# A change to a kernel

A Trainium2 kernel in Tile. Each change is traced through the code before it is run; then its result is given, and at the end why.

## The inputs

From the reference program:

~~~python
D_MODEL = 1024
BATCH = 1
SEQ = 512
DEPTH = 1
DEC_BATCH = 1
DEC_SEQ = 1024
PAST_LEN = 128
N_FOURIER_GROUPS = 4
FOURIER_GROUP_DIM = 128
FOURIER_WIDTH = N_FOURIER_GROUPS * FOURIER_GROUP_DIM
N_RET_HEADS = 8
RET_QK_DIM = 64
RET_V_DIM = 128
RET_QK_WIDTH = N_RET_HEADS * RET_QK_DIM
RET_V_WIDTH = N_RET_HEADS * RET_V_DIM
CHUNK = 128
ROPE_THETA = 10000.0
D_FF = 2816
CONV_WIDTH = 3
NORM_EPS = 1e-6
GN_EPS = 1e-5
IN_SPLITS = [FOURIER_WIDTH, RET_QK_WIDTH, RET_QK_WIDTH, RET_V_WIDTH, RET_V_WIDTH, D_MODEL, D_MODEL]
IN_WIDTH = sum(IN_SPLITS)
kernel_name = "hybrid_fnet_retention_convglu_encoder"
_drawn_inputs = setup_inputs
def setup_inputs(seed: int = 0) -> dict:
    key = jax.random.key(seed)
    ks = jax.random.split(key, 16)
    f32 = jnp.float32
    gamma0 = 1.0 - 2.0 ** (-5.0 - np.arange(N_RET_HEADS, dtype=np.float32))
    logit0 = jnp.asarray(np.log(gamma0 / (1.0 - gamma0)).astype(np.float32))
    decay_logit = logit0[None, None, :] + 0.05 * jax.random.normal(ks[7], (DEPTH, 2, N_RET_HEADS), f32)
    return {
        "x_prompt": jax.random.normal(ks[0], (BATCH, SEQ, D_MODEL), f32),
        "x_sample": jax.random.normal(ks[1], (DEC_BATCH, DEC_SEQ, D_MODEL), f32),
        "norm1_g": 1.0 + 0.02 * jax.random.normal(ks[2], (DEPTH, D_MODEL), f32),
        "w_in": jax.random.normal(ks[3], (DEPTH, D_MODEL, IN_WIDTH), f32) * D_MODEL ** -0.5,
        "w_four_proj": jax.random.normal(ks[4], (DEPTH, FOURIER_WIDTH, D_MODEL), f32) * FOURIER_WIDTH ** -0.5,
        "w_ret_proj": jax.random.normal(ks[5], (DEPTH, RET_V_WIDTH, D_MODEL), f32) * RET_V_WIDTH ** -0.5,
        "w_out": jax.random.normal(ks[6], (DEPTH, D_MODEL, D_MODEL), f32) * D_MODEL ** -0.5,
        "ret_decay_logit": decay_logit,
        "norm2_g": 1.0 + 0.02 * jax.random.normal(ks[8], (DEPTH, D_MODEL), f32),
        "w_up": jax.random.normal(ks[9], (DEPTH, D_MODEL, 2 * D_FF), f32) * D_MODEL ** -0.5,
        "conv_w": jax.random.normal(ks[10], (DEPTH, CONV_WIDTH, D_FF), f32) * CONV_WIDTH ** -0.5,
        "conv_b": 0.01 * jax.random.normal(ks[11], (DEPTH, D_FF), f32),
        "w_down": jax.random.normal(ks[12], (DEPTH, D_FF, D_MODEL), f32) * D_FF ** -0.5,
        "final_norm_g": 1.0 + 0.02 * jax.random.normal(ks[13], (D_MODEL,), f32),
    }
def setup_inputs(seed=0):
    import zlib
    import numpy as np
    out = dict(_drawn_inputs(seed))
    spreads = {}
    factors = {'norm1_g': 3.409, 'norm2_g': 4.077, 'conv_b': 23.395, 'final_norm_g': 7.509}
    for name, (base, spread) in spreads.items():
        noise = np.random.default_rng([zlib.crc32(name.encode()), seed]).standard_normal(out[name].shape)
        drawn = base * np.exp(spread * noise) if base else spread * noise
        out[name] = __import__('jax').numpy.asarray(drawn.astype(out[name].dtype))
    for name, factor in factors.items():
        out[name] = (out[name] * factor).astype(out[name].dtype)
    return out
~~~

## The kernel

This version passes the check below.

~~~python
from contextlib import ExitStack
import numpy as np
import concourse.bass as bass
from concourse import mybir
F32 = mybir.dt.float32
F32R = mybir.dt.float32r
AF = mybir.ActivationFunctionType
ALU = mybir.AluOpType
PSUM = bass.MemoryType.PSUM
DRAM = bass.MemoryType.DRAM
P = 128
KD = 8
TC = 512
FF = 22
HEADS = 8
EPS = 1e-6
GN_EPS = 1e-5
LOG2E = 1.4426950408889634
SEQS = ((0, 4, 0, 1), (4, 8, 1, 2))
SL_F, SL_GA, SL_GRET, SL_QKV, SL_GB = 0, 4, 12, 20, 36
SL_RP, SL_WO, SL_UP, SL_DN = 44, 52, 60, 104
N_SLABS = 126
C_ID, C_CS, C_POS, C_SEL, C_END = 0, 128, 256, 260, 388
R_A1, R_A2, R_COS, R_SIN, R_END = 0, 128, 256, 512, 1024
V_G1, V_G2, V_GF, V_CW, V_CB, V_DL, V_END = 0, 8, 16, 24, 90, 112, 128
def emit(ctx, tc, x, wsl, wfour, tab, cst, rcst, vec, out):
    nc = tc.nc
    const = ctx.enter_context(tc.tile_pool(name="const", bufs=1))
    dram = ctx.enter_context(tc.tile_pool(name="spill", bufs=1, space=DRAM))
    upool = ctx.enter_context(tc.tile_pool(name="u", bufs=24))
    psp = ctx.enter_context(tc.tile_pool(name="ps", bufs=8, space=PSUM))
    def bank(cols=512):
        t = psp.tile([P, 512], F32, name="bank", tag="bank")
        return t if cols == 512 else t[:, :cols]
    cs = const.tile([P, C_END], F32, name="cs")
    vc = const.tile([P, V_END], F32, name="vc")
    ones = const.tile([P, 1], F32, name="ones")
    nc.gpsimd.memset(ones, 1.0)
    mhalf = const.tile([P, 8], F32, name="mhalf")
    nc.gpsimd.memset(mhalf, -0.5)
    two = const.tile([P, 1], F32, name="two")
    nc.gpsimd.memset(two, 2.0)
    ident = cs[:, C_ID:C_ID + P]
    nc.sync.dma_start(vc, vec)
    def spill(name):
        return dram.tile([P, TC], F32, name=name, tag=name)
    ma_d = [[spill(f"ma{n}_{t}") for t in range(3)] for n in range(KD)]
    sb_d = [[spill(f"sb{n}_{t}") for t in range(3)] for n in range(KD)]
    og_d = [[spill(f"og{n}_{t}") for t in range(3)] for n in range(KD)]
    x2_d = [[spill(f"xx{n}_{t}") for t in range(3)] for n in range(KD)]
    def utile(kind, dtype=F32R):
        return upool.tile([P, TC], dtype, name=kind, tag=kind)
    def split(h, l, src):
        nc.scalar.copy(h, src)
        nc.vector.tensor_tensor(l, src, h.bitcast(F32), op=ALU.subtract)
    state = {}
    def tmp(name):
        pool, tag, bufs = state["tmp"]
        return pool.tile([P, TC], F32, name=name, tag=tag, bufs=bufs)
    def slab(src, cols=1024):
        pool = state["w"]
        r = pool.tile([P, 1032], F32, name="wr", tag="wr", bufs=2)
        l = pool.tile([P, 1032], F32R, name="wl", tag="wl", bufs=state["nw"])
        h = pool.tile([P, 1032], F32R, name="wh", tag="wh", bufs=state["nw"])
        nc.sync.dma_start(r[:, :cols], src)
        split(h[:, :cols], l[:, :cols], r[:, :cols])
        return h, l
    def wslab(i):
        return slab(wsl[i])
    def mm3(o, lh, ll, rh, rl, first, last):
        nc.tensor.matmul(o, lh, rh, start=first, stop=False)
        nc.tensor.matmul(o, ll, rh, start=False, stop=False)
        nc.tensor.matmul(o, lh, rl, start=False, stop=last)
    def proj_steps(ps, w, act):
        for k in range(KD):
            c = slice(k * P, (k + 1) * P)
            mm3(ps, w[0][:, c], w[1][:, c], act[0][k], act[1][k], k == 0, k == KD - 1)
            if k in (2, 5):
                yield
    def proj(w, act):
        ps = bank()
        for _ in proj_steps(ps, w, act):
            pass
        return ps
    def rstd_cols(acc):
        ps = bank(4)
        for c in range(4):
            nc.tensor.matmul(ps[:, c:c + 1], acc[:, c * P:(c + 1) * P], ones, start=True, stop=True)
        v = const.tile([P, 4], F32, name="nv", tag="nv", bufs=1)
        r = const.tile([P, 4], F32, name="nr", tag="nr", bufs=9)
        nc.vector.tensor_scalar(v, ps, 1.0 / 1024.0, EPS, op0=ALU.mult, op1=ALU.add)
        nc.gpsimd.tensor_tensor(r, v, mhalf[:, 0:4], op=ALU.pow)
        return r
    def rstd_rows(r):
        ps = bank()
        for c in range(4):
            nc.tensor.matmul(ps[:, c * P:(c + 1) * P], r[:, c:c + 1].broadcast_to([P, P]), ident,
                             start=True, stop=True)
        return ps
    class SumSq:
        def __init__(self, first=None):
            self.acc, self.first = None, first
        def add(self, src):
            sq = self.first if self.acc is None and self.first is not None else tmp("sq")
            nc.scalar.activation(sq, src, AF.Square)
            if self.acc is None:
                self.acc = sq
            else:
                nc.vector.tensor_tensor(self.acc, self.acc, sq, op=ALU.add)
    bctx = ExitStack()
    rc = bctx.enter_context(tc.tile_pool(name="rc", bufs=1, reuse_waits="tile"))
    state.update(w=bctx.enter_context(tc.tile_pool(name="wB", bufs=1, reuse_waits="tile")), nw=5)
    fctx = ExitStack()
    pqp = fctx.enter_context(tc.tile_pool(name="pq", bufs=1, side="right", reuse_waits="tile"))
    f1ctx = ExitStack()
    fp = f1ctx.enter_context(tc.tile_pool(name="f1", bufs=13, side="right", reuse_waits="tile"))
    state["tmp"] = fp, "f2", 13
    u = [None] * 3
    rcol, rrow = [None] * 3, [None] * 3
    class Prep:
        def __init__(self, t):
            self.t = t
            self.ss = SumSq(rc.tile([P, R_END], F32, name="rs", tag="rs")[:, :TC] if t == 0 else None)
            self.xs = []
            u[t] = ([], [])
        def load(self, k):
            xs = tmp("xs") if self.t == 2 else utile(("uh", "ul")[self.t], F32)
            nc.sync.dma_start(xs, x[self.t, k])
            g = vc[:, V_G1 + k:V_G1 + k + 1]
            h, l = utile("uh"), utile("ul")
            nc.scalar.activation(h, xs, AF.Identity, scale=g)
            nc.vector.scalar_tensor_tensor(l, xs, g, h.bitcast(F32), op0=ALU.mult, op1=ALU.subtract)
            u[self.t][0].append(h)
            u[self.t][1].append(l)
            self.xs.append(xs)
        def square(self):
            self.ss.add(self.xs.pop(0))
        def both(self):
            for k in range(KD):
                self.load(k)
                self.square()
        def cols(self):
            rcol[self.t] = rstd_cols(self.ss.acc)
        def rows(self):
            ps = rstd_rows(rcol[self.t])
            rrow[self.t] = rc.tile([P, TC], F32, name=f"rrow{self.t}")
            nc.scalar.copy(rrow[self.t], ps)
    def f_slab(pr, kk):
        return wslab(SL_F + 2 * pr + kk)
    def f_mm(ps, g, t, k):
        c = slice((k % 4) * 256 + g % 2 * P, (k % 4) * 256 + (g % 2 + 1) * P)
        w = wf[g // 2][k // 4]
        mm3(ps, w[0][:, c], w[1][:, c], u[t][0][k], u[t][1][k], k == 0, k == KD - 1)
    ft = {}
    def f_evac(t, g, ps):
        ft[t, g] = fp.tile([P, TC], F32, name="ft", tag="f2")
        nc.scalar.copy(ft[t, g], ps)
    def f_proj(t, g):
        ps = bank()
        for k in range(KD):
            f_mm(ps, g, t, k)
        f_evac(t, g, ps)
    pq = {}
    z64 = [[fp.tile([P, n, 4], F32R, name=f"z64{i}{n}", bufs=1) for i in range(2)] for _, n, _, _ in SEQS]
    def channel_dft(si, pr):
        c0, ncs, t0, nt = SEQS[si]
        zt = []
        for c2 in range(ncs // 2):
            ps = bank()
            zh = fp.tile([P, 512], F32R, name="zh", tag="f2")
            zl = fp.tile([P, 512], F32R, name="zl", tag="f2")
            for j in range(2):
                c = 2 * c2 + j
                b = slice(j * 256, (j + 1) * 256)
                o = ps[:, b].rearrange("p (q g j) -> p q g j", q=2, g=2)
                for gi in range(2):
                    src = ft[t0 + c // 4, 2 * pr + gi]
                    nc.tensor.matmul(o[:, :, gi], src[:, (c % 4) * P:(c % 4 + 1) * P],
                                     cs[:, C_CS:C_CS + P], start=True, stop=True)
                r = rcol[t0 + c // 4][:, c % 4:c % 4 + 1]
                nc.scalar.activation(zh[:, b], ps[:, b], AF.Identity, scale=r)
                nc.vector.scalar_tensor_tensor(zl[:, b], ps[:, b], r, zh.bitcast(F32)[:, b],
                                               op0=ALU.mult, op1=ALU.subtract)
            for z, zz in ((zh, z64[si][0]), (zl, z64[si][1])):
                nc.vector.tensor_copy(zz[:, 2 * c2:2 * c2 + 2, 2 * pr:2 * pr + 2],
                                      z.bitcast(F32).rearrange("p (c q x) -> p c q x", c=2, q=2)[:, :, 1, 0:128:64])
            zt.append((zh, zl))
        return zt
    def sequence_dft(si, zts):
        c0, ncs, t0, nt = SEQS[si]
        spans = nt
        acc = {pr: [[bank(258) for _ in range(spans)] for _ in range(2)] for pr in zts}
        acc64 = [bank(258) for _ in range(spans)] if 1 in zts else []
        per = 4 // (2 * spans)
        for c in range(ncs):
            if c % per == 0:
                th, tl = slab(tab[si * 2 + c // per], 1032)
            b = (c % 2) * 256
            for pr, zt in zts.items():
                zh, zl = zt[c // 2]
                for q in range(2):
                    for s in range(spans):
                        col = ((c % per) * 2 * spans + q * spans + s) * 258
                        m = slice(b + q * P, b + (q + 1) * P)
                        args = (th[:, col:col + 258], tl[:, col:col + 258], c == 0, c == ncs - 1)
                        mm3(acc[pr][q][s], zh[:, m], zl[:, m], *args)
                        if q == 0 and pr == 1:
                            mm3(acc64[s][0:4], z64[si][0][:, c], z64[si][1][:, c], *args)
        w = spans * 258
        for pr in zts:
            for q in range(2):
                h = pqp.tile([P, w], F32R, name=f"pq{si}{pr}{q}h")
                l = pqp.tile([P, w], F32R, name=f"pq{si}{pr}{q}l")
                for s in range(spans):
                    m = slice(s * 258, (s + 1) * 258)
                    split(h[:, m], l[:, m], acc[pr][q][s])
                pq[si, pr, q] = h, l
        if not acc64:
            return
        m64 = fp.tile([P, 516], F32, name="m64", tag="m64", bufs=1)
        n64 = pqp.tile([P, w], F32R, name=f"n64{si}")
        for s in range(spans):
            nc.scalar.copy(m64[0:4, s * 258:(s + 1) * 258], acc64[s][0:4])
        for s in range(spans):
            m = slice(s * 258, (s + 1) * 258)
            ps = bank(258)
            nc.tensor.matmul(ps, cs[0:4, C_SEL:C_SEL + P], m64[0:4, m], start=True, stop=True)
            nc.scalar.copy(n64[:, m], ps)
            nc.vector.tensor_tensor(n64[32:64, m], ps[32:64], n64.bitcast(F32)[32:64, m], op=ALU.subtract)
        pq[si, 64] = n64
    preps = [Prep(0)]
    preps[0].load(0)
    wf = [[f_slab(0, 0)], [f_slab(1, 0)]]
    for k in range(1, KD):
        preps[0].load(k)
    for pr in range(2):
        wf[pr].append(f_slab(pr, 1))
    for k in range(KD):
        preps[0].square()
    nc.sync.dma_start(cs, cst)
    fps = [bank() for _ in range(4)]
    for k in range(KD):
        for g in range(4):
            f_mm(fps[g], g, 0, k)
    preps[0].cols()
    for g in range(4):
        f_evac(0, g, fps[g])
    preps.append(Prep(1))
    preps[1].both()
    f_proj(1, 0)
    z00 = channel_dft(0, 0)
    f_proj(1, 1)
    z01 = channel_dft(0, 1)
    preps[1].cols()
    preps.append(Prep(2))
    preps[2].both()
    sequence_dft(0, {0: z00, 1: z01})
    f_proj(2, 0)
    f_proj(2, 1)
    preps[2].cols()
    rs = rc.tile([P, R_END], F32, name="rs", tag="rs")
    nc.sync.dma_start(rs, rcst)
    def small(name, cols=16):
        return rc.tile([P, cols], F32, name=name)
    dl = vc[:, V_DL:V_DL + 16]
    a = const.tile([P, 16], F32, name="nv", tag="nv", bufs=1)
    e, z, z2, pl, l2 = (small(n) for n in ("de", "dz", "dz2", "dp", "dl2"))
    nc.vector.scalar_tensor_tensor(a, dl, -1.0, dl, op0=ALU.mult, op1=ALU.max)
    nc.vector.tensor_scalar(a, a, -LOG2E, None, op0=ALU.mult)
    nc.gpsimd.tensor_tensor(e, two.broadcast_to([P, 16]), a, op=ALU.pow)
    nc.vector.tensor_scalar(z, e, 2.0, None, op0=ALU.add)
    nc.vector.reciprocal(z2, z)
    nc.vector.tensor_tensor(z, e, z2, op=ALU.mult)
    nc.vector.tensor_tensor(z2, z, z, op=ALU.mult)
    nc.vector.tensor_scalar(pl, z2, 2.0 / 19.0, None, op0=ALU.mult)
    for m in (17, 15, 13, 11, 9, 7, 5, 3):
        nc.vector.scalar_tensor_tensor(pl, pl, 2.0 / m, z2, op0=ALU.add, op1=ALU.mult)
    nc.vector.scalar_tensor_tensor(pl, pl, 2.0, z, op0=ALU.add, op1=ALU.mult)
    nc.vector.tensor_scalar(z, dl, 0.0, None, op0=ALU.min)
    nc.vector.tensor_tensor(z, z, pl, op=ALU.subtract)
    nc.vector.tensor_scalar(l2, z, LOG2E, None, op0=ALU.mult)
    ex = rc.tile([P, 2, 2, 8], F32, name="ex")
    for which in range(2):
        for d in range(2):
            col = C_POS + 2 * which + d
            nc.vector.tensor_scalar(ex[:, which, d], l2[:, 8 * d:8 * d + 8], cs[:, col:col + 1], None, op0=ALU.mult)
    qk_dec = rc.tile([P, 2, 2, 8], F32, name="qk_dec")
    nc.gpsimd.tensor_tensor(qk_dec.rearrange("p a b c -> p (a b c)"), two.broadcast_to([P, 32]),
                            ex.rearrange("p a b c -> p (a b c)"), op=ALU.pow)
    nc.vector.tensor_scalar(qk_dec[:, 0], qk_dec[:, 0], 0.125, None, op0=ALU.mult)
    gx = small("gx", 8)
    nc.vector.tensor_scalar(gx[0:64], l2[0:64, 0:8], 128.0, None, op0=ALU.mult)
    nc.vector.tensor_scalar(gx[64:128], l2[64:128, 8:16], 128.0, None, op0=ALU.mult)
    g128 = small("g128", 8)
    nc.gpsimd.tensor_tensor(g128, two.broadcast_to([P, 8]), gx, op=ALU.pow)
    decD, decT = {}, {}
    def decay_d(hp):
        D = rc.tile([P, 2, P], F32, name="D", tag="D", bufs=4)
        for i in range(2):
            h = 2 * hp + i
            nc.vector.tensor_scalar(D[:, i], rs[:, R_A1:R_A1 + P], l2[:, h:h + 1], None, op0=ALU.mult)
            nc.vector.scalar_tensor_tensor(D[:, i], rs[:, R_A2:R_A2 + P], l2[:, 8 + h:9 + h], D[:, i],
                                           op0=ALU.mult, op1=ALU.add)
        D = D.rearrange("p h n -> p (h n)")
        decD[hp] = D
        for q in range(4):
            m = slice(64 * q, 64 * (q + 1))
            nc.gpsimd.tensor_tensor(D[:, m], two.broadcast_to([P, 64]), D[:, m], op=ALU.pow)
    def decay_t(hp):
        TD = rc.tile([P, 2, P], F32, name="TD", tag="TD", bufs=2)
        ps = bank(256)
        for i in range(2):
            h = 2 * hp + i
            nc.vector.tensor_copy(TD[:, i].rearrange("p (d j) -> p d j", d=2),
                                  qk_dec[:, 0, :, h].unsqueeze(2).broadcast_to([P, 2, 64]))
            nc.tensor.transpose(ps[:, i * P:(i + 1) * P], TD[:, i], ident)
        decT[hp] = TD.rearrange("p h n -> p (h n)")
        nc.vector.tensor_copy(decT[hp], ps)
    for hp in range(4):
        decay_d(hp)
    z10 = channel_dft(1, 0)
    for g in (2, 3):
        for t in (1, 2):
            f_proj(t, g)
    sequence_dft(1, {0: z10})
    sequence_dft(1, {1: channel_dft(1, 1)})
    for q in preps:
        q.rows()
    f1ctx.close()
    def gate(pool, tag, ps, t):
        sg = pool.tile([P, TC], F32, name="sg", tag=tag)
        nc.vector.tensor_tensor(sg, ps, rrow[t], op=ALU.mult)
        nc.scalar.activation(sg, sg, AF.Sigmoid)
        return sg
    f2ctx = ExitStack()
    f2 = f2ctx.enter_context(tc.tile_pool(name="f2", bufs=2, side="right", reuse_waits="tile"))
    for n in range(KD):
        wp = state["w"]
        ra = wp.tile([P, 1032], F32, name="wr", tag="wr", bufs=2)
        rb = f2.tile([P, 512], F32, name="rb", tag="rb")
        wl = wp.tile([P, 1032], F32R, name="wl", tag="wl", bufs=state["nw"])
        wh = wp.tile([P, 1032], F32R, name="wh", tag="wh", bufs=state["nw"])
        nc.sync.dma_start(ra[:, :640], wfour[n, :, 0:640])
        nc.sync.dma_start(rb[:, :512], wfour[n, :, 640:1152])
        nc.vector.tensor_tensor(ra[:, 0:256], ra[:, 0:256], rb[:, 0:256], op=ALU.add)
        nc.vector.tensor_tensor(ra[:, 256:512], ra[:, 256:512], rb[:, 256:512], op=ALU.subtract)
        split(wh[:, :640], wl[:, :640], ra[:, :640])
        nc.vector.tensor_copy(wh[64:96, 512:640], wl[64:96, 512:640])
        br = f2.tile([P, 3 * TC], F32, name="br", tag="br")
        for si, (c0, ncs, t0, nt) in enumerate(SEQS):
            S = nt * TC
            b = br[:, t0 * TC:t0 * TC + S]
            for s in range(nt):
                m = slice(s * 258, (s + 1) * 258)
                pe, po = bank(258), bank(258)
                for q, ps in ((0, pe), (1, po)):
                    for pr in range(2):
                        c = slice((2 * q + pr) * P, (2 * q + pr + 1) * P)
                        h, l = pq[si, pr, q]
                        mm3(ps, wh[:, c], wl[:, c], h[:, m], l[:, m], pr == 0, q == 1 and pr == 1)
                    if q == 0:
                        nc.tensor.matmul(ps, wh[:, 512:640], pq[si, 64][:, m], start=False, stop=True)
                ob = f2.tile([P, 258], F32, name="ob", tag="ob")
                nc.scalar.copy(ob, po)
                lo = s * 258
                hi = min(lo + 258, S // 2 + 1)
                nc.vector.tensor_tensor(b[:, lo:hi], pe[:, :hi - lo], ob[:, :hi - lo], op=ALU.add)
                rl, rh = max(lo, 1), min(hi, S // 2)
                nc.vector.tensor_tensor(b[:, S - rl:S - rh:-1], pe[:, rl - lo:rh - lo], ob[:, rl - lo:rh - lo],
                                        op=ALU.subtract)
        wga = wslab(SL_GA + n)
        for t in range(3):
            sg = gate(f2, "sga", proj(wga, u[t]), t)
            nc.vector.tensor_tensor(sg, sg, br[:, t * TC:(t + 1) * TC], op=ALU.mult)
            nc.sync.dma_start(ma_d[n][t], sg)
    f2ctx.close()
    fctx.close()
    sides = []
    def drive(main):
        for _ in main:
            for sd in list(sides):
                if next(sd, sides) is sides:
                    sides.remove(sd)
    rctx = ExitStack()
    rp = rctx.enter_context(tc.tile_pool(name="ret", bufs=2, side="right", reuse_waits="tile"))
    qbds = []
    for i in range(2):
        qbd = rp.tile([P, 2, P], F32, name=f"qbd{i}", tag=f"qbd{i}", bufs=1)
        nc.gpsimd.memset(qbd, 0.0)
        qbds.append(qbd)
    turn = [0]
    class Seq:
        def __init__(self, hp, si):
            self.hp, self.si = hp, si
            self.S, self.qd, self.os = {}, {}, {}
            self.st = None
        def s_tile(self, c):
            if c not in self.S:
                self.S[c] = rp.tile([P, 256], F32, name="S", tag="S", bufs=8)
            return self.S[c]
    def ret_chunk(sq, c, ps):
        hp = sq.hp
        c0, ncs, t0, nt = SEQS[sq.si]
        S = sq.S
        pr = rp.tile([P, 512], F32, name="pr", tag="pr")
        nc.scalar.activation(pr, ps, AF.Identity, scale=rcol[t0 + c // 4][:, c % 4:c % 4 + 1])
        v = pr[:, 256:512]
        t1 = rp.tile([P, 4, 2, 32], F32, name="t1", tag="t1")
        t2 = rp.tile([P, 4, 2, 32], F32, name="t2", tag="t2", bufs=1)
        cos = rs[:, R_COS + 32 * c:R_COS + 32 * (c + 1)]
        sin = rs[:, R_SIN + 64 * c:R_SIN + 64 * (c + 1)].rearrange("p (s j) -> p s j", s=2)
        nc.vector.tensor_tensor(t1.rearrange("p a s j -> p (a s) j"),
                                pr[:, 0:256].rearrange("p (a j) -> p a j", j=32),
                                cos.unsqueeze(1).broadcast_to([P, 8, 32]), op=ALU.mult)
        nc.vector.tensor_tensor(t2, pr[:, 0:256].rearrange("p (a s j) -> p a s j", s=2, j=32)[:, :, ::-1, :],
                                sin.unsqueeze(1).broadcast_to([P, 4, 2, 32]), op=ALU.mult)
        r = rp.tile([P, 384], F32, name="r", tag="r")
        t1f, t2f = (q.rearrange("p a s j -> p a (s j)") for q in (t1, t2))
        nc.vector.tensor_tensor(r[:, 0:256].rearrange("p (h d j) -> p h d j", h=2, d=2),
                                t1f[:, 0:2].unsqueeze(2).broadcast_to([P, 2, 2, 64]),
                                t2f[:, 0:2].unsqueeze(2).broadcast_to([P, 2, 2, 64]), op=ALU.add)
        rk = r[:, 256:384].rearrange("p (h j) -> p h j", h=2)
        nc.vector.tensor_tensor(rk, t1f[:, 2:4], t2f[:, 2:4], op=ALU.add)
        kd = rp.tile([P, 2, 2, 64], F32, name="kd", tag="kd")
        nc.gpsimd.tensor_tensor(kd, rk.unsqueeze(2).broadcast_to([P, 2, 2, 64]),
                                qk_dec[:, 1, :, 2 * hp:2 * hp + 2].rearrange("p d h -> p h d")
                                .unsqueeze(3).broadcast_to([P, 2, 2, 64]), op=ALU.mult)
        yield
        yield
        tp = bank(384)
        for i in (2, 0, 1):
            nc.tensor.transpose(tp[:, i * P:(i + 1) * P], r[:, i * P:(i + 1) * P], ident)
        kT = rp.tile([P, P], F32, name="kT", tag="kT")
        nc.scalar.copy(kT, tp[:, 256:384])
        qbd = qbds[turn[0] % 2]
        turn[0] += 1
        nc.scalar.copy(qbd[0:64, 0], tp[0:64, 0:P])
        nc.vector.tensor_copy(qbd[64:128, 1], tp[64:128, P:2 * P])
        qd = sq.qd[c] = rp.tile([P, 256], F32, name="qd", tag="qd", bufs=9)
        nc.vector.tensor_tensor(qd, tp[:, 0:256], decT[hp], op=ALU.mult)
        yield
        sp = bank(256)
        nc.tensor.matmul(sp, kT, qbd.rearrange("p h n -> p (h n)"), start=True, stop=True)
        sT = rp.tile([P, 256], F32, name="sT", tag="sT")
        nc.vector.scalar_tensor_tensor(sT, sp, 0.125, decD[hp], op0=ALU.mult, op1=ALU.mult)
        yield
        kvp = bank()
        for i in range(2):
            m = slice(i * P, (i + 1) * P)
            nc.tensor.matmul(kvp[:, 256 + i * P:256 + (i + 1) * P], kd[:, i].rearrange("p d j -> p (d j)"),
                             v[:, m], start=True, stop=True)
        for i in range(2):
            m = slice(i * P, (i + 1) * P)
            nc.tensor.matmul(kvp[:, m], sT[:, m], v[:, m], start=True, stop=True)
        if c == 0:
            nc.gpsimd.memset(sq.s_tile(0)[0:64], 0.0)
        if c + 1 < ncs:
            nxt = sq.s_tile(c + 1)
            if c == 0:
                nc.scalar.copy(nxt[0:64], kvp[0:64, 256:512])
            else:
                for i in range(2):
                    m = slice(i * P, (i + 1) * P)
                    nc.vector.scalar_tensor_tensor(nxt[0:64, m], S[c][0:64, m],
                                                   g128[0:64, 2 * hp + i:2 * hp + i + 1],
                                                   kvp[0:64, 256 + i * P:256 + (i + 1) * P],
                                                   op0=ALU.mult, op1=ALU.add)
        else:
            nc.gpsimd.memset(S[c][64:128], 0.0)
        if c > 0:
            nc.scalar.copy(S[c - 1][64:128], kvp[64:128, 256:512])
        sq.os[c] = rp.tile([P, 256], F32, name="o", tag="o", bufs=12)
        nc.scalar.copy(sq.os[c], kvp[:, 0:256])
        if c == ncs - 1:
            sides.append(ret_states(sq))
    def ret_states(sq):
        hp = sq.hp
        c0, ncs, t0, nt = SEQS[sq.si]
        S, qd, os = sq.S, sq.qd, sq.os
        for c in range(ncs - 2, 0, -1):
            for i in range(2):
                m = slice(i * P, (i + 1) * P)
                nc.vector.scalar_tensor_tensor(S[c - 1][64:128, m], S[c][64:128, m],
                                               g128[64:128, 2 * hp + i:2 * hp + i + 1],
                                               S[c - 1][64:128, m], op0=ALU.mult, op1=ALU.add)
        yield
        for q in range(nt):
            st = rp.tile([P, 4, 2, 6], F32, name="st", tag="st")
            mv = rp.tile([P, 4, 2, 2], F32, name="mv", tag="mv")
            rr = rp.tile([P, 8], F32, name="rr", tag="rr")
            for j in range(3, -1, -1) if q == 0 and nt == 1 else range(4):
                c = 4 * q + j
                ps = bank(256)
                for i in range(2):
                    m = slice(i * P, (i + 1) * P)
                    nc.tensor.matmul(ps[:, m], qd[c][:, m], S[c][:, m], start=True, stop=True)
                nc.vector.tensor_tensor(os[c], ps, os[c], op=ALU.add)
                for i in range(2):
                    nc.vector.bn_stats(st[:, j, i], os[c][:, i * P:(i + 1) * P])
                    nc.vector.bn_aggr(mv[:, j, i], st[:, j, i])
                yield
            nc.vector.tensor_scalar(rr, mv.rearrange("p j i s -> p (j i) s")[:, :, 1], GN_EPS, None, op0=ALU.add)
            nc.gpsimd.tensor_tensor(rr, rr, mhalf, op=ALU.pow)
            yield
            yield
            for j in range(4):
                c = 4 * q + j
                for i in range(2):
                    m = slice(i * P, (i + 1) * P)
                    nc.vector.tensor_scalar(os[c][:, m], os[c][:, m], mv[:, j, i, 0:1],
                                            rr[:, 2 * j + i:2 * j + i + 1], op0=ALU.subtract, op1=ALU.mult)
            yield
    def ret_store(sq, q, i, sg):
        t = SEQS[sq.si][2] + q
        ps = bank()
        for j in range(4):
            nc.tensor.transpose(ps[:, j * P:(j + 1) * P], sq.os[4 * q + j][:, i * P:(i + 1) * P], ident)
        nc.vector.tensor_tensor(sg, ps, sg, op=ALU.mult)
        nc.sync.dma_start(og_d[2 * sq.hp + i][t], sg)
    def ret_stores(todo):
        for args in todo:
            ret_store(*args)
            yield
    def ret_main():
        for hp in range(4):
            wq = [wslab(SL_QKV + 4 * hp + i) for i in range(4)]
            seqs = []
            for si in range(2):
                c0, ncs, t0, nt = SEQS[si]
                sq = Seq(hp, si)
                seqs.append(sq)
                for c in range(ncs):
                    t = t0 + c // 4
                    tok = slice((c % 4) * P, (c % 4 + 1) * P)
                    ps = bank()
                    for k in range(KD):
                        col = slice((k % 2) * 512, (k % 2 + 1) * 512)
                        wh, wl = (w[:, col] for w in wq[k // 2])
                        mm3(ps, u[t][0][k][:, tok], u[t][1][k][:, tok], wh, wl, k == 0, k == KD - 1)
                        if k in (2, 5):
                            yield
                    sides.append(ret_chunk(sq, c, ps))
                    yield
            wg = [wslab(SL_GRET + 2 * hp + i) for i in range(2)]
            todo = []
            for t in range(3):
                for i in range(2):
                    ps = bank()
                    for _ in proj_steps(ps, wg[i], u[t]):
                        yield
                    g = rp.tile([P, TC], F32, name="g", tag="g")
                    sg = rp.tile([P, TC], F32, name="sg", tag="sg", bufs=4)
                    nc.vector.tensor_tensor(g, ps, rrow[t], op=ALU.mult)
                    nc.scalar.activation(sg, g, AF.Sigmoid)
                    nc.gpsimd.tensor_tensor(sg, g, sg, op=ALU.mult)
                    todo.append((seqs[0], 0, i, sg) if t == 0 else (seqs[1], t - 1, i, sg))
                    yield
                if t == 0 and hp < 3:
                    decay_t(hp + 1)
                if t == 0:
                    sides.append(ret_stores(todo))
                    todo = []
            sides.append(ret_stores(todo))
    def gb_main(ns, pool, tag):
        for n in ns:
            wgb = wslab(SL_GB + n)
            for t in range(3):
                ps = bank()
                for _ in proj_steps(ps, wgb, u[t]):
                    yield
                sg = gate(pool, tag, ps, t)
                nc.sync.dma_start(sb_d[n][t], sg)
                yield
    decay_t(0)
    drive(ret_main())
    drive(gb_main(range(5), rp, "g"))
    while sides:
        drive([0])
    rctx.close()
    cctx = ExitStack()
    cp = cctx.enter_context(tc.tile_pool(name="mrg", bufs=5, side="right", reuse_waits="tile"))
    def og_split(t):
        gh, gl = [], []
        for k in range(KD):
            o = cp.tile([P, TC], F32, name="og", tag="st")
            l = cp.tile([P, TC], F32R, name="gl", tag="gl", bufs=KD)
            h = cp.tile([P, TC], F32R, name="gh", tag="gh", bufs=KD)
            nc.sync.dma_start(o, og_d[k][t])
            split(h, l, o)
            gh.append(h)
            gl.append(l)
        return gh, gl
    drive(gb_main(range(5, 6), cp, "st"))
    og = og_split(0)
    drive(gb_main(range(6, 8), cp, "st"))
    bctx.close()
    state.update(w=ctx.enter_context(tc.tile_pool(name="wC", bufs=1, reuse_waits="tile")), nw=4)
    state["tmp"] = state["w"], "nt", 4
    mp = cctx.enter_context(tc.tile_pool(name="mh", bufs=KD, side="right", reuse_waits="tile"))
    u2 = [None] * 3
    def norm2(t, xs, ss):
        r = rstd_cols(ss.acc)
        yield
        ps = rstd_rows(r)
        u2[t] = ([], [])
        for k in range(KD):
            s = tmp("xn")
            nc.vector.scalar_tensor_tensor(s, xs[k], vc[:, V_G2 + k:V_G2 + k + 1], ps, op0=ALU.mult, op1=ALU.mult)
            xs[k] = None
            h, l = utile("uh"), utile("ul")
            u2[t][0].append(h)
            u2[t][1].append(l)
            split(h, l, s)
    pend = None
    for t in range(3):
        mh, ml = [], []
        for n in range(KD):
            w = wslab(SL_RP + n)
            ps = proj(w, og)
            l = mp.tile([P, TC], F32R, name="ml", tag="ml")
            h = mp.tile([P, TC], F32R, name="mh", tag="mh")
            sb = cp.tile([P, TC], F32, name="sb", tag="st")
            ma = cp.tile([P, TC], F32, name="ma", tag="st")
            nc.sync.dma_start(sb, sb_d[n][t])
            nc.sync.dma_start(ma, ma_d[n][t])
            nc.vector.tensor_tensor(sb, ps, sb, op=ALU.mult)
            nc.gpsimd.tensor_tensor(sb, sb, ma, op=ALU.add)
            split(h, l, sb)
            mh.append(h)
            ml.append(l)
            if pend:
                if next(pend, 0) == 0:
                    pend = None
        if t < 2:
            og = og_split(t + 1)
        ss = SumSq()
        xs = []
        for n in range(KD):
            w = wslab(SL_WO + n)
            ps = proj(w, (mh, ml))
            xr = utile("uh", F32)
            nc.sync.dma_start(xr, x[t, n])
            nc.vector.tensor_tensor(xr, ps, xr, op=ALU.add)
            nc.sync.dma_start(x2_d[n][t], xr)
            ss.add(xr)
            xs.append(xr)
        pend = norm2(t, xs, ss)
    groups = ((0,), (1, 2))
    ys = {}
    pool = {}
    def up(gi, j):
        dp = pool["d"]
        ts = groups[gi]
        n = len(ts) * TC
        w = wslab(SL_UP + 2 * j)
        hc = dp.tile([P, 2 * TC], F32, name="hc", tag="hc", bufs=2)
        cw = [vc[:, V_CW + 3 * j + i:V_CW + 3 * j + i + 1] for i in range(3)]
        hps = []
        for i, t in enumerate(ts):
            ps = proj(w, u2[t])
            nc.scalar.activation(hc[:, i * TC:(i + 1) * TC], ps, AF.Identity,
                                 bias=vc[:, V_CB + j:V_CB + j + 1], scale=cw[1])
            hps.append(ps)
        for i, ps in enumerate(hps):
            o = i * TC
            e = min(o + TC + 1, n)
            s = hc[:, o + 1:e]
            nc.vector.scalar_tensor_tensor(s, ps[:, :e - o - 1], cw[0], s, op0=ALU.mult, op1=ALU.add)
            b = max(o - 1, 0)
            s = hc[:, b:o + TC - 1]
            nc.vector.scalar_tensor_tensor(s, ps[:, b + 1 - o:TC], cw[2], s, op0=ALU.mult, op1=ALU.add)
        nc.scalar.activation(hc[:, :n], hc[:, :n], AF.Gelu)
        w = wslab(SL_UP + 2 * j + 1)
        al = dp.tile([P, 2 * TC], F32R, name="al", tag="al", bufs=3)
        ah = dp.tile([P, 2 * TC], F32R, name="ah", tag="ah", bufs=3)
        for i, t in enumerate(ts):
            ps = proj(w, u2[t])
            m = slice(i * TC, (i + 1) * TC)
            nc.vector.tensor_tensor(hc[:, m], ps, hc[:, m], op=ALU.mult)
        split(ah[:, :n], al[:, :n], hc[:, :n])
        return ah, al
    def final(t, ss):
        r = rstd_cols(ss.acc)
        yield
        ps = rstd_rows(r)
        rr = pool["d"].tile([P, 2 * TC], F32, name="hc", tag="hc", bufs=2)[:, :TC]
        nc.scalar.copy(rr, ps)
        for n in range(KD):
            y = ys[t, n]
            if t < 2 or n > 4:
                nc.gpsimd.tensor_tensor(y, y, rr, op=ALU.mult)
            else:
                nc.vector.tensor_tensor(y, y, ps, op=ALU.mult)
            nc.sync.dma_start(out[t, n], y)
    late = []
    def tick():
        for it in list(late):
            if next(it, late) is late:
                late.remove(it)
    def down(gi, b, acts):
        dp = pool["d"]
        ts = groups[gi]
        ws = [wslab(SL_DN + 2 * b + i) for i in range(2)]
        last = b == FF // 2 - 1
        for i, t in enumerate(ts):
            m = slice(i * TC, (i + 1) * TC)
            ss = SumSq()
            for n in range(KD):
                c = slice(n * P, (n + 1) * P)
                ps = bank()
                for q in range(2):
                    mm3(ps, ws[q][0][:, c], ws[q][1][:, c], acts[q][0][:, m], acts[q][1][:, m], q == 0, q == 1)
                if b == 0:
                    y = dp.tile([P, TC], F32, name="y", tag="y", bufs=16)
                    ys[t, n] = y
                    x2 = tmp("x2")
                    nc.sync.dma_start(x2, x2_d[n][t])
                    nc.vector.tensor_tensor(y, ps, x2, op=ALU.add)
                else:
                    y = ys[t, n]
                    nc.vector.tensor_tensor(y, ps, y, op=ALU.add)
                if last:
                    ss.add(y)
                    nc.scalar.activation(y, y, AF.Identity, scale=vc[:, V_GF + n:V_GF + n + 1])
                if n % 2:
                    tick()
            if last:
                late.append(final(t, ss))
    todo = None
    for gi in range(2):
        for b in range(FF // 2):
            if gi == 0 and b == 0:
                late.append(pend)
                w0 = None
                cctx.close()
                pool["d"] = ctx.enter_context(tc.tile_pool(name="ffn", bufs=5, side="right", reuse_waits="tile"))
            acts = [up(gi, 2 * b)]
            tick()
            if todo:
                down(*todo)
            acts.append(up(gi, 2 * b + 1))
            todo = (gi, b, acts)
    down(*todo)
    while late:
        tick()
def _layout(inputs):
    f = lambda a: np.ascontiguousarray(a, dtype=np.float32)
    xs = np.concatenate([np.asarray(inputs["x_prompt"])[0], np.asarray(inputs["x_sample"])[0]], axis=0)
    x = f(xs.reshape(3, TC, KD, P).transpose(0, 2, 3, 1))
    def cols(w, n):
        return w[:, n * P:(n + 1) * P].reshape(KD, P, P).transpose(1, 0, 2).reshape(P, 1024)
    w_in = np.asarray(inputs["w_in"])[0]
    w_up = np.asarray(inputs["w_up"])[0]
    w_dn = np.asarray(inputs["w_down"])[0]
    w_rp = np.asarray(inputs["w_ret_proj"])[0]
    w_o = np.asarray(inputs["w_out"])[0]
    w_f = np.asarray(inputs["w_four_proj"])[0]
    sl = []
    for pr in range(2):
        sl += list(w_in[:, pr * 256:(pr + 1) * 256].reshape(2, 4, P, 256).transpose(0, 2, 1, 3).reshape(2, P, 1024))
    sl += [cols(w_in[:, 3584:4608], n) for n in range(8)]
    sl += [cols(w_in[:, 2560:3584], n) for n in range(8)]
    for hp in range(4):
        g = np.concatenate([w_in[:, 512 + hp * 128:512 + (hp + 1) * 128],
                            w_in[:, 1024 + hp * 128:1024 + (hp + 1) * 128],
                            w_in[:, 1536 + hp * 256:1536 + (hp + 1) * 256]], axis=1)
        g = g.reshape(4, 2, P, 512).transpose(0, 2, 1, 3).reshape(4, P, 1024)
        sl += list(g)
    sl += [cols(w_in[:, 4608:5632], n) for n in range(8)]
    sl += [cols(w_rp, n) for n in range(8)]
    sl += [cols(w_o, n) for n in range(8)]
    for j in range(FF):
        sl += [cols(w_up, j), cols(w_up, FF + j)]
    sl += [w_dn[j * P:(j + 1) * P] for j in range(FF)]
    wsl = f(np.stack(sl))
    w3 = w_f.reshape(4, 128, 1024)
    z = np.zeros((1, 1024), np.float32)
    rows = np.zeros((P, 1152 // P, 1024), np.float32)
    for pr in range(2):
        for gi in range(2):
            w = w3[2 * pr + gi]
            m = slice(gi * 64, gi * 64 + 64)
            up_, dn_ = w[0:64], np.concatenate([z, w[127:64:-1]])
            rows[m, pr] = up_
            rows[m, 5 + pr] = dn_
            rows[m, 2 + pr] = dn_
            rows[m, 7 + pr] = np.concatenate([z, w[1:64]])
    for g in range(4):
        for r in (0, 32, 64):
            rows[r + g, 4] = w3[g, 64]
    wfour = f(rows.reshape(P, 9, KD, P).transpose(2, 0, 1, 3).reshape(KD, P, 1152))
    tab = []
    for S, spans in ((512, 1), (1024, 2)):
        s = np.arange(spans * 258, dtype=np.int64)
        t = np.arange(S, dtype=np.int64)
        ang = 2.0 * np.pi * ((t[:, None] * s[None, :]) % S) / S
        both = np.concatenate([np.cos(ang), np.sin(ang)], axis=1) / np.sqrt(S * 128.0)
        per = 2 // spans
        both = both.reshape(S // (P * per), per, P, spans * 516).transpose(0, 2, 1, 3)
        tab.append(both.reshape(-1, P, 1032))
    tab = f(np.concatenate(tab))
    cst = np.zeros((P, C_END), np.float32)
    cst[:, C_ID:C_ID + P] = np.eye(P)
    i = np.arange(P)
    ang = 2.0 * np.pi * ((i[:, None] * i[None, :]) % P) / P
    cst[:, C_CS:C_CS + 65] = np.cos(ang[:, 0:65])
    cst[:, C_CS + 65:C_CS + P] = np.sin(ang[:, 1:64])
    cst[:, C_POS:C_POS + 4] = np.stack([i + 1, 128 - i, 127 - i, i], axis=1)
    for g in range(4):
        for r in (0, 32, 64):
            cst[g, C_SEL + r + g] = 1.0
    rcst = np.zeros((P, R_END), np.float32)
    d = i[None, :] - i[:, None]
    rcst[:, R_A1:R_A1 + P] = np.maximum(d, 0)
    rcst[:, R_A2:R_A2 + P] = np.maximum(-d, 0)
    inv = (10000.0 ** (-np.arange(0, 64, 2, dtype=np.float32) / np.float32(64))).astype(np.float32)
    ang = (np.arange(1024, dtype=np.float32)[:, None] * inv[None, :]).astype(np.float32).astype(np.float64)
    ang = ang.reshape(8, P, 32).transpose(1, 0, 2)
    rcst[:, R_COS:R_COS + 256] = np.cos(ang).reshape(P, 256)
    rcst[:, R_SIN:R_SIN + 512] = np.stack([-np.sin(ang), np.sin(ang)], axis=2).reshape(P, 512)
    vec = np.zeros((P, V_END), np.float32)
    vec[:, V_G1:V_G1 + 8] = np.asarray(inputs["norm1_g"])[0].reshape(8, P).T
    vec[:, V_G2:V_G2 + 8] = np.asarray(inputs["norm2_g"])[0].reshape(8, P).T
    vec[:, V_GF:V_GF + 8] = np.asarray(inputs["final_norm_g"]).reshape(8, P).T
    vec[:, V_CW:V_CW + 66] = np.asarray(inputs["conv_w"])[0].reshape(3, FF, P).transpose(2, 1, 0).reshape(P, 66)
    vec[:, V_CB:V_CB + FF] = np.asarray(inputs["conv_b"])[0].reshape(FF, P).T
    vec[:, V_DL:V_DL + 16] = np.asarray(inputs["ret_decay_logit"])[0].reshape(1, 16)
    return [("x", x), ("wsl", wsl), ("wfour", wfour), ("tab", tab), ("cst", f(cst)), ("rcst", f(rcst)),
            ("vec", f(vec))]
def kernel(**inputs):
    import concourse.bacc as _bacc
    import concourse.tile as _tile
    from concourse.bass_utils import run_bass_kernel_spmd as _run
    arrays = _layout(inputs)
    nc = _bacc.Bacc("TRN2", target_bir_lowering=False, num_devices=1, dynamic_dma_scratch_size=1024)
    args = [nc.dram_tensor(n, a.shape, F32, kind="ExternalInput").ap() for n, a in arrays]
    out = nc.dram_tensor("out", (3, KD, P, TC), F32, kind="ExternalOutput").ap()
    with _tile.TileContext(nc) as tc, ExitStack() as ctx:
        emit(ctx, tc, *args, out)
    r = _run(nc, [dict(arrays)], core_ids=[0])
    y = np.asarray(r.results[0]["out"]).transpose(0, 3, 1, 2).reshape(3 * TC, 1024)
    return np.ascontiguousarray(y[None, :TC]), np.ascontiguousarray(y[None, TC:])
~~~

## The check

Each version is built for the chip and then run in the instruction-level simulator with its race detector on. The run must end, and the outputs must be finite and agree with the reference within bounds. A version can fail by a data race, a semaphore race, a deadlock, NaN or inf, wrong values, a read of memory that it has not written, or a refusal by the build. The simulator fills memory that was never written with NaN and refuses most reads of bytes that still belong to an earlier tile. Tile gives a tile its slot at its first write; tiles of one tag take their slots in the order in which the code first writes them, while other ready work may be reordered; a deadlock over slots is found when the kernel is built.

## Change 1, to the kernel above

~~~diff
--- before.py
+++ after.py
@@ -123,22 +123,26 @@
             self.ss = SumSq(rc.tile([P, R_END], F32, name="rs", tag="rs")[:, :TC] if t == 0 else None)
             self.xs = []
             u[t] = ([], [])
-        def load(self, k):
-            xs = tmp("xs") if self.t == 2 else utile(("uh", "ul")[self.t], F32)
-            nc.sync.dma_start(xs, x[self.t, k])
+        def fetch(self):
+            xs = utile(("uh", "ul")[self.t if self.t < 2 else len(self.xs) % 2], F32)
+            (nc.sync if self.t == 2 else nc.scalar).dma_start(xs, x[self.t, len(self.xs)])
+            self.xs.append(xs)
+        def scale(self):
+            k = len(u[self.t][0])
+            xs = self.xs[k]
             g = vc[:, V_G1 + k:V_G1 + k + 1]
             h, l = utile("uh"), utile("ul")
             nc.scalar.activation(h, xs, AF.Identity, scale=g)
             nc.vector.scalar_tensor_tensor(l, xs, g, h.bitcast(F32), op0=ALU.mult, op1=ALU.subtract)
             u[self.t][0].append(h)
             u[self.t][1].append(l)
-            self.xs.append(xs)
-        def square(self):
-            self.ss.add(self.xs.pop(0))
+        def square(self, k):
+            self.ss.add(self.xs[k])
+            self.xs[k] = None
         def both(self):
             for k in range(KD):
-                self.load(k)
-                self.square()
+                self.scale()
+                self.square(k)
         def cols(self):
             rcol[self.t] = rstd_cols(self.ss.acc)
         def rows(self):
@@ -206,6 +210,7 @@
                         mm3(acc[pr][q][s], zh[:, m], zl[:, m], *args)
                         if q == 0 and pr == 1:
                             mm3(acc64[s][0:4], z64[si][0][:, c], z64[si][1][:, c], *args)
+            yield
         w = spans * 258
         for pr in zts:
             for q in range(2):
@@ -228,16 +233,35 @@
             nc.scalar.copy(n64[:, m], ps)
             nc.vector.tensor_tensor(n64[32:64, m], ps[32:64], n64.bitcast(F32)[32:64, m], op=ALU.subtract)
         pq[si, 64] = n64
-    preps = [Prep(0)]
-    preps[0].load(0)
+    def gate(pool, tag, ps, t, bufs=None):
+        sg = pool.tile([P, TC], F32, name="sg", tag=tag, bufs=bufs)
+        nc.vector.tensor_tensor(sg, ps, rrow[t], op=ALU.mult)
+        nc.scalar.activation(sg, sg, AF.Sigmoid)
+        return sg
+    def gb_main(ns, pool, tag, bufs=None):
+        for n in ns:
+            wgb = wslab(SL_GB + n)
+            for t in range(3):
+                ps = bank()
+                for _ in proj_steps(ps, wgb, u[t]):
+                    yield
+                sg = gate(pool, tag, ps, t, bufs)
+                nc.sync.dma_start(sb_d[n][t], sg)
+                yield
+    preps = [Prep(t) for t in range(3)]
+    preps[0].fetch()
     wf = [[f_slab(0, 0)], [f_slab(1, 0)]]
     for k in range(1, KD):
-        preps[0].load(k)
+        preps[0].fetch()
     for pr in range(2):
         wf[pr].append(f_slab(pr, 1))
+    nc.sync.dma_start(cs, cst)
     for k in range(KD):
-        preps[0].square()
-    nc.sync.dma_start(cs, cst)
+        preps[1].fetch()
+    for k in range(KD):
+        preps[0].scale()
+    for k in range(KD):
+        preps[0].square(k)
     fps = [bank() for _ in range(4)]
     for k in range(KD):
         for g in range(4):
@@ -245,16 +269,16 @@
     preps[0].cols()
     for g in range(4):
         f_evac(0, g, fps[g])
-    preps.append(Prep(1))
     preps[1].both()
+    for k in range(KD):
+        preps[2].fetch()
     f_proj(1, 0)
     z00 = channel_dft(0, 0)
     f_proj(1, 1)
     z01 = channel_dft(0, 1)
     preps[1].cols()
-    preps.append(Prep(2))
     preps[2].both()
-    sequence_dft(0, {0: z00, 1: z01})
+    list(sequence_dft(0, {0: z00, 1: z01}))
     f_proj(2, 0)
     f_proj(2, 1)
     preps[2].cols()
@@ -319,19 +343,19 @@
     for hp in range(4):
         decay_d(hp)
     z10 = channel_dft(1, 0)
-    for g in (2, 3):
-        for t in (1, 2):
-            f_proj(t, g)
-    sequence_dft(1, {0: z10})
-    sequence_dft(1, {1: channel_dft(1, 1)})
+    todo = [(t, g) for g in (2, 3) for t in (1, 2)]
+    for i, _ in enumerate(sequence_dft(1, {0: z10})):
+        if i % 2 == 0 and todo:
+            f_proj(*todo.pop(0))
     for q in preps:
         q.rows()
+    z11 = channel_dft(1, 1)
+    fill = gb_main(range(1), fp, "f2", 13)
+    next(fill)
+    for _ in sequence_dft(1, {1: z11}):
+        next(fill, None)
+    list(fill)
     f1ctx.close()
-    def gate(pool, tag, ps, t):
-        sg = pool.tile([P, TC], F32, name="sg", tag=tag)
-        nc.vector.tensor_tensor(sg, ps, rrow[t], op=ALU.mult)
-        nc.scalar.activation(sg, sg, AF.Sigmoid)
-        return sg
     f2ctx = ExitStack()
     f2 = f2ctx.enter_context(tc.tile_pool(name="f2", bufs=2, side="right", reuse_waits="tile"))
     for n in range(KD):
@@ -561,19 +585,9 @@
                     sides.append(ret_stores(todo))
                     todo = []
             sides.append(ret_stores(todo))
-    def gb_main(ns, pool, tag):
-        for n in ns:
-            wgb = wslab(SL_GB + n)
-            for t in range(3):
-                ps = bank()
-                for _ in proj_steps(ps, wgb, u[t]):
-                    yield
-                sg = gate(pool, tag, ps, t)
-                nc.sync.dma_start(sb_d[n][t], sg)
-                yield
     decay_t(0)
     drive(ret_main())
-    drive(gb_main(range(5), rp, "g"))
+    drive(gb_main(range(1, 5), rp, "g"))
     while sides:
         drive([0])
     rctx.close()
~~~

### Trace

1. The diff, hunk by hunk.
- `Prep.load` becomes `fetch` and `scale`. `fetch` puts xs in tag "uh" (t=0), "ul" (t=1), or alternately "uh"/"ul" (t=2, by `len(self.xs) % 2`). Previously t=2 used `tmp("xs")`, tag "f2". DMAs for t=0 and 1 move to the ACT queue.
- `square(k)` indexes instead of popping, and `both` runs `scale` then `square(k)` with no load.
- `sequence_dft` becomes a generator that yields once per c.
- `gate` and `gb_main` move up and gain `bufs`.
- The opening fetches preps[0] and preps[1] before any scale; `cs` loads earlier; preps[2] is fetched after `preps[1].both()`.
- The last f_proj calls interleave with `sequence_dft(1, {0: z10})`, `rows()` moves earlier, and `gb_main(range(1), fp, "f2", 13)` fills `sequence_dft(1, {1: z11})`.
- The later `gb_main` starts at n=1.

2. The u pool. `upool` has `bufs=24`, and `utile` uses `tag=kind`, so there are 24 "uh" slots and 24 "ul" slots. Everything surviving the preparation is 3 x 8 = 24 h tiles in "uh" and 24 l tiles in "ul", so any xs in these tags must be gone by the time the last h and l are written. In the old code t=2's xs were outside these tags. Now they are inside.

3. First writes in order for t=0 and t=1.
- preps[0].fetch x 8: uh holds 8 xs.
- preps[1].fetch x 8: ul holds 8 xs.
- preps[0].scale x 8: uh 16, ul 16.
- preps[0].square(0..7) reads the uh xs; after that those 8 uh slots can be released.
- preps[1].both: k=0..7 writes h (uh reaches 24 tiles written) and l (ul reaches 24). Each fits without waiting on anything. Its squares release the 8 ul xs.
State after: uh = h0 8, h1 8, 8 free; ul = l0 8, l1 8, 8 free. No trouble so far.

4. preps[2].fetch x 8. `len(self.xs)` runs 0..7 and the tile is appended after the DMA, so xs0, xs2, xs4, xs6 go to "uh" and xs1, xs3, xs5, xs7 go to "ul". Free slots: uh 4, ul 4.

5. preps[2].both, run by hand. Each trip takes one uh slot for h and one ul slot for l, then `self.ss.add(self.xs[k])` lets xs k go.
- k=0..3: h and l take the four free slots of each tag. Released meanwhile: xs0, xs2 (uh), xs1, xs3 (ul).
- k=4: h takes xs0's slot, l takes xs1's. Then xs4 (uh) is released.
- k=5: h takes xs2's slot, l takes xs3's. Then xs5 (ul) is released.
- k=6: h takes xs4's slot, l takes xs5's. Then xs6 (uh) is released.
- k=7: h takes xs6's slot. For l, ul holds l0 8, l1 8, l2 k=0..6, which is 23, plus xs7, which is 24. There is no free ul slot.

6. Can l for k=7 get a slot any other way? Its first write is `nc.vector.scalar_tensor_tensor(l, xs, g, h.bitcast(F32), ...)` with `xs = self.xs[7]`. The only temporary left in "ul" is xs7, which this very instruction reads. A tile is released after all its accessors, so xs7's slot opens only after this instruction, and this instruction needs the slot. Hoisting `square(7)` does not help, since the l instruction itself remains an accessor.

7. Could an l of t=0 or t=1 be released instead? u[0] and u[1] are read by `proj(wga, u[t])`, `ret_main` and `gb_main(range(6, 8), ...)`. In those, weight slabs rotate through `tag="wl"` with `bufs=5`, and each gate slab is also read for t=2 with `u[2]`, l7 included. The slabs after the first few cannot be allocated until that use ends, so the last readers of u[0] and u[1] wait on l7 of t=2. The cycle has no exit. In "uh" the even split works because xs7 is not in it; the asymmetry falls on the odd index 7.

8. Does the odd/even split get rescued by first-write order? All eight `preps[2].fetch()` calls precede `preps[2].both()` in the code, and tiles of one tag are first written in code order, so xs7 takes its ul slot before l2 k=0..7 on every schedule. It cannot be postponed, and the count in step 5 stands.

9. Remaining places, briefly.
- DMA issue from `nc.scalar`: a plain load from ACT is HWDGE and legal; Tile supplies its waits.
- `gate` uses `rrow[t]`; `q.rows()` runs before `fill` is first advanced, so all three exist. `rows` needs rcol, set by three `cols()` calls earlier, and `cs`, loaded earlier still.
- PSUM in the last `sequence_dft`: acc 2 x 2 = 4 banks and acc64 2 banks, with one fill bank open, 7 of 8; one remains for the next fill projection.
- f_proj interleave: eight yields, i = 0, 2, 4, 6 pop four entries, so `ft` for g=2,3 and t=1,2 exists before `channel_dft(1, 1)`.
- "wl" there: wf[1] holds 2 slabs, leaving 3 for table slabs. With `fill`, one slab is held and 4 remain.
- "f2" has 13: z11 takes 8 and at most four ft are live, at most 12, and sg takes slots as ft and z are released.
- sb_d[0] is written by `gb_main(range(1), ...)` and the others by `range(1, 5)`, `range(5, 6)` and `range(6, 8)`, so all eight are covered.

10. Weighing. None of the other places shows a fault. The slot cycle on "ul" at k=7 is independent of schedule: the write of the eighth low part needs the slot of its own input. The forecast is a deadlock over slots, found while the kernel is being built, before any race or value could show.

Verdict before the run: it deadlocks (chance of passing: 3 in 100).

### Result

The version deadlocked.

~~~text
DeadlockException: Deadlock detected!
Tile uh_8632 (needed by I-8633, InstDMACopy from kernel.py::656) is waiting for a slot of tag 'uh' (without tag= or offset=, a tile's tag is its name) of pool 'u' (bufs=24); all of that tag's slots are held by uh_245, uh_249, uh_253, uh_257, uh_261, uh_265, uh_269, uh_273, uh_416, uh_422, uh_429, uh_436, uh_443, uh_450, uh_457, uh_464, uh_602, uh_608, uh_615, uh_622, uh_629, uh_636, uh_643, uh_650.
Tile ul_651 (needed by I-653, InstTensorScalarPtr from kernel.py::136) is waiting for a slot of tag 'ul' (without tag= or offset=, a tile's tag is its name) of pool 'u' (bufs=24); all of that tag's slots are held by ul_246, ul_250, ul_254, ul_258, ul_262, ul_266, ul_270, ul_274, ul_417, ul_423, ul_430, ul_437, ul_444, ul_451, ul_458, ul_465, ul_485, ul_603, ul_609, ul_616, ul_623, ul_630, ul_637, ul_644.
Tile wh_1018 (needed by I-1020, InstTensorCopy from kernel.py::54) is waiting for a slot of tag 'wh' (without tag= or offset=, a tile's tag is its name) of pool 'wB' (bufs=5); all of that tag's slots are held by wh_1000, wh_198, wh_218, wh_224, wh_955.
Tile wr_1079 (needed by I-1082, InstDMACopy from kernel.py::65) is waiting for a slot of tag 'wr' (without tag= or offset=, a tile's tag is its name) of pool 'wB' (bufs=2); all of that tag's slots are held by wr_1016, wr_1061.
Tile TD_4985 (needed by I-4987, InstTensorCopy from kernel.py::338) is waiting for a slot of tag 'TD' (without tag= or offset=, a tile's tag is its name) of pool 'rc' (bufs=2); all of that tag's slots are held by TD_2938, TD_3841.
If the tiles on a line above must be live at the same time, raise bufs= for their tag or give some of them another tag.
  line 852, in kernel: with _tile.TileContext(nc) as tc, ExitStack() as ctx:
~~~

## Trying a fix

Steps 5 and 6 found it: `ul_651` is the low part for k=7, and the lone holder `ul_485` is its input xs7. Tag "uh" would only block `uh_650` likewise, so xs7 needs another slot; tag "m64" is idle until `sequence_dft`.

~~~diff
--- before.py
+++ after.py
@@ -125,5 +125,8 @@
             u[t] = ([], [])
         def fetch(self):
-            xs = utile(("uh", "ul")[self.t if self.t < 2 else len(self.xs) % 2], F32)
+            if self.t == 2 and len(self.xs) == KD - 1:
+                xs = fp.tile([P, TC], F32, name="xs", tag="m64", bufs=1)
+            else:
+                xs = utile(("uh", "ul")[self.t if self.t < 2 else len(self.xs) % 2], F32)
             (nc.sync if self.t == 2 else nc.scalar).dma_start(xs, x[self.t, len(self.xs)])
             self.xs.append(xs)
~~~

At k=7 "ul" now holds 16 + 7 = 23 tiles, leaving a slot for the last low part. The 516-column "m64" slot fits 512 columns and costs no space; its next writer follows the last square in code order. At that square "f2" needs 8 z, 2 ft and 2 squares, 12 of 13. The waits on "uh", "wh", "wr" and "TD" look like consequences. The moved gate work, not yet simulated, is the remaining risk. Chance of passing: 87 in 100.

The patched version passed the check.

The pass confirms that moving xs7 to "m64" ends the deadlock; the patched version was not run on a chip. The patch cures the fault. It gives up one overlap: the first write of `m64` in `sequence_dft(0, ...)` must now wait for all accessors of xs7, its low part and its square included. The other seven t=2 inputs still borrow "uh" and "ul". The pass does not prove any hunk of the change alone.

## Why change 1 failed

Tile frees a slot only when all accessors of its tile are done, and gives the slots of one tag in the code order of first writes. A result therefore cannot take the slot of an input that its own write reads; the message bears this out. Before the change `tmp("xs")` protected these lines: the t=2 inputs sat in "f2", leaving "uh" and "ul" to the results.

On a chip. The build stops while the instructions are being ordered, so no program exists and nothing reaches a chip.

The trace in hindsight. Steps 5 and 6 decided it and hold: 8 + 8 + 7 + 1 = 24 in "ul". Step 7, that no low part of t=0 or t=1 frees a slot, is settled: all 16 are among the holders. Step 8's order holds by the code order of first writes, and the message agrees with it: xs7 holds a slot while the last low part of t=2 waits for one. Step 9's side checks could not be tested in the failing version, which was never built; its PSUM, f_proj and sb_d lines stand unchanged in the patched version, which passed. No second fault showed.

To carry over. When temporaries share a tag with long-lived results, count the slots at each result's first write, the last trip's included. Check that a slot is free there, or is held by a tile whose accessors can all finish without that write; the write's own input is never such a tile.
